# A change to a kernel

A Trainium2 kernel in Tile for eight cores. Each change is traced through the code before it is run; then its result is given, and at the end why.

## The inputs

From the reference program:

~~~python
D_MODEL = 1024
BATCH = 1
SEQ = 2048
DEPTH = 1
N_MEM = 256
GLA_HEADS = 4
GLA_DK = D_MODEL // 16
GLA_DV = D_MODEL // 8
GLA_RANK = 16
GLA_GATE_NORM = 16.0
GLA_CHUNK = 64
SB_HEADS = 4
SB_DH = D_MODEL // 16
SB_BLOCK = 128
SB_GROUPS = 8
MEM_HEADS = 4
MEM_DH = D_MODEL // 16
GLA_QK_W = GLA_HEADS * GLA_DK
GLA_V_W = GLA_HEADS * GLA_DV
SB_W = SB_HEADS * SB_DH
MEM_W = MEM_HEADS * MEM_DH
D_MIX = GLA_V_W + SB_W + MEM_W
SPLIT_NAMES = ("gla_q", "gla_k", "gla_v", "gla_gate", "gla_alpha",
               "sb_q", "sb_k", "sb_v", "sb_gate", "mem_q", "mem_gate")
SPLIT_SIZES = (GLA_QK_W, GLA_QK_W, GLA_V_W, GLA_V_W, GLA_RANK,
               SB_W, SB_W, SB_W, SB_W, MEM_W, MEM_W)
D_IN = 3088
ALPHA = (2.0 * DEPTH) ** 0.25
BETA = (8.0 * DEPTH) ** -0.25
LN_EPS = 1e-5
RMS_EPS = 1e-6
kernel_name = "gla_stickbreaking_memxattn_deepnorm_hybrid"
_drawn_inputs = setup_float32
def setup_float32(seed: int = 0) -> dict:
    key = jax.random.key(0)
    ks = jax.random.split(key, 10)
    x = jax.random.normal(ks[0], (BATCH, SEQ, D_MODEL), jnp.float32)
    mem = jax.random.normal(ks[1], (BATCH, N_MEM, D_MODEL), jnp.float32)
    col_scale = np.full((D_IN,), D_MODEL ** -0.5, np.float32)
    off = 0
    for name, n in zip(SPLIT_NAMES, SPLIT_SIZES):
        if name in ("gla_v", "sb_v"):
            col_scale[off:off + n] *= BETA
        off += n
    w_in = jax.random.normal(ks[2], (DEPTH, D_MODEL, D_IN), jnp.float32) * jnp.asarray(col_scale)
    w_alpha2 = jax.random.normal(ks[3], (DEPTH, GLA_RANK, GLA_QK_W), jnp.float32) * GLA_RANK ** -0.5
    b_alpha = 0.1 * jax.random.normal(ks[4], (DEPTH, GLA_QK_W), jnp.float32)
    gla_norm_w = 1.0 + 0.02 * jax.random.normal(ks[5], (DEPTH, GLA_DV), jnp.float32)
    mkv_scale = np.concatenate([np.full((MEM_W,), D_MODEL ** -0.5, np.float32),
                                np.full((MEM_W,), D_MODEL ** -0.5 * BETA, np.float32)])
    w_mem_kv = jax.random.normal(ks[6], (DEPTH, D_MODEL, 2 * MEM_W), jnp.float32) * jnp.asarray(mkv_scale)
    w_out = jax.random.normal(ks[7], (DEPTH, D_MIX, D_MODEL), jnp.float32) * (D_MIX ** -0.5 * BETA)
    ln_g = 1.0 + 0.02 * jax.random.normal(ks[8], (DEPTH, D_MODEL), jnp.float32)
    ln_b = 0.02 * jax.random.normal(ks[9], (DEPTH, D_MODEL), jnp.float32)
    return {"x": x, "mem": mem, "w_in": w_in, "w_alpha2": w_alpha2, "b_alpha": b_alpha,
            "gla_norm_w": gla_norm_w, "w_mem_kv": w_mem_kv, "w_out": w_out,
            "ln_g": ln_g, "ln_b": ln_b}
def setup_float32(seed=0):
    import zlib
    import numpy as np
    out = dict(_drawn_inputs(seed))
    spreads = {}
    factors = {'mem': 6.657,
     'b_alpha': 6.255,
     'gla_norm_w': 43.02,
     'w_mem_kv': 5.744,
     'ln_g': 8.984,
     'ln_b': 8.555}
    for name, (base, spread) in spreads.items():
        noise = np.random.default_rng([zlib.crc32(name.encode()), seed]).standard_normal(out[name].shape)
        drawn = base * np.exp(spread * noise) if base else spread * noise
        out[name] = __import__('jax').numpy.asarray(drawn.astype(out[name].dtype))
    for name, factor in factors.items():
        out[name] = (out[name] * factor).astype(out[name].dtype)
    return out
def setup_inputs():
    return {k: jnp.asarray(v).astype(jnp.bfloat16) for k, v in setup_float32(0).items()}
~~~

## The kernel

This version passes the check below.

~~~python
import numpy as np
import ml_dtypes
import concourse.bass as bass
import concourse.tile as tile
from concourse import mybir
from concourse.libnrt import PhysicalAddress, get_dma_mask_from_physical, logical_to_physical_core_id
BF = mybir.dt.bfloat16
F32 = mybir.dt.float32
AF = mybir.ActivationFunctionType
OP = mybir.AluOpType
AX = mybir.AxisListType
GROUPS = [list(range(8))]
ALPHA = 2.0 ** 0.25
LN_EPS = 1e-5
RMS_EPS = 1e-6
NARM = 512
ECLAMP = 2.35e17
def input_shard_spec():
    return {}
def _tables():
    bf = ml_dtypes.bfloat16
    k = np.arange(128)[:, None]
    j = np.arange(128)[None, :]
    ident = (k == j).astype(np.float32)
    incl = (k >= j).astype(np.float32)
    comp = (k < j).astype(np.float32)
    rms = np.full((128, 128), 1.0 / 128.0, np.float32)
    tri64 = ((k % 64) <= np.arange(64)[None, :]).astype(np.float32)
    cb = np.concatenate([ident, incl, comp, rms, tri64], axis=1).astype(bf)
    tri = (k < j).astype(np.float32)
    one = np.ones((128, 128), np.float32)
    zero = np.zeros((128, 128), np.float32)
    pm = np.stack([np.concatenate([zero, tri], 1), np.concatenate([tri, one], 1)]).astype(bf)
    cf = np.zeros((2, 128, 8), np.float32)
    cf[:, :64, 0] = 1.0 / 16.0
    cf[:, 64:, 0] = -1.0 / 16.0
    cf[:, :64, 1] = np.log(0.125)
    cf[:, 64:, 2] = 1.0
    cf[1, :, 3] = 1.0
    cf[:, :, 4] = RMS_EPS
    cf[:, :, 5] = LN_EPS
    return cb, pm, cf
def kernel(tc, ins, outs):
    nc = tc.nc
    POOL = mybir.EngineType.Pool
    out = outs[0]
    cb_np, pm_np, cf_np = _tables()
    cb_d = nc.inline_tensor(cb_np, name="cb_tab")
    pm_d = nc.inline_tensor(pm_np, name="pm_tab")
    cf_d = nc.inline_tensor(cf_np, name="cf_tab")
    pid = nc.partition_id()
    par = pid % 2
    hd = pid // 2
    x3 = ins["x"].rearrange("o (b s r) c -> (o s) r b c", s=2, r=128)
    w_in = ins["w_in"][0].rearrange("(kt p) c -> p kt c", p=128)
    with (
        tc.sbuf_pool(name="c", bufs=1) as cp,
        tc.sbuf_pool(name="wk", bufs=1) as wp,
        tc.psum_pool(name="ps", bufs=4) as pp,
        tc.psum_pool(name="psz", bufs=1) as pz,
        tc.psum_pool(name="psr", bufs=1) as pr,
    ):
        nc.scalar.preload_act_table_set("natural_log_exp_and_others")
        cb = cp.tile([128, 576], BF, name="cb")
        cf = cp.tile([128, 8], F32, name="cf")
        pm = cp.tile([128, 2, 128], BF, name="pm")
        xr = cp.tile([128, 8, 1024], BF, name="xr", tag="big")
        wT1 = cp.tile([128, 8, 128], BF, name="wT1")
        wT2 = cp.tile([128, 8, 128], BF, name="wT2")
        wT3 = cp.tile([128, 8, 128], BF, name="wT3")
        wT4 = cp.tile([128, 8, 128], BF, name="wT4")
        wT5 = cp.tile([128, 8, 128], BF, name="wT5")
        wR = cp.tile([128, 8, 192], BF, name="wR")
        wkv = cp.tile([128, 8, 128], BF, name="wkv")
        memr = cp.tile([128, 2, 1024], BF, name="memr")
        wout = cp.tile([128, 8, 1024], BF, name="wout")
        wa2 = cp.tile([128, 128], BF, name="wa2")
        nwb = cp.tile([128, 1], BF, name="nwb")
        lngb = cp.tile([128, 2, 1024], BF, name="lngb")
        xres = [cp.tile([128, 1024], BF, name=f"xres{g}") for g in range(2)]
        zt = cp.tile([128, 512], BF, name="zt")
        nc.vector.memset(zt[:], 0.0)
        zero128 = zt[:, 0:128]
        warm = pp.tile([128, 512], F32, name="warm", tag="ps")
        for i in range(14):
            nc.tensor.matmul(warm[:], zero128, zt[:], start=True, stop=True)
        nc.vector.memset(wT5[:, :, 64:128], 0.0)
        nc.vector.memset(wa2[:], 0.0)
        rmask_t = cp.tile([128, 8, 64], F32, name="rmask")
        nc.vector.memset(rmask_t[:], 1.0)
        nc.vector.memset(rmask_t[:, :, 0:1], 0.0)
        def wl(eng, dst, base, n):
            eng.dma_start(out=dst, in_=w_in[:, :, bass.ds(base + hd * n, n)])
        def xl(i):
            nc.sync.dma_start(
                out=xr[:, 2 * i:2 * i + 2, :],
                in_=x3[bass.ds(par, 1), :, 2 * i:2 * i + 2, :].rearrange("s r b c -> (s r) b c"),
            )
        nc.scalar.dma_start(out=cb[:], in_=cb_d[:])
        xl(0)
        wl(nc.scalar, wT1[:, :, 0:64], 1552, 64)
        wl(nc.scalar, wT1[:, :, 64:128], 1808, 64)
        xl(1)
        wl(nc.scalar, wR[:, :, 0:64], 2064, 64)
        wl(nc.sync, wR[:, :, 64:192], 512, 128)
        xl(2)
        xl(3)
        wl(nc.sync, wT5[:, :, 0:64], 2576, 64)
        nc.sync.dma_start(out=wT5[:, :, 64:80], in_=w_in[:, :, 1536:1552])
        nc.gpsimd.dma_start(out=pm[:], in_=pm_d[bass.ds(par, 1), :, :].rearrange("s p (a c) -> (s p) a c", a=2))
        nc.gpsimd.dma_start(out=cf[:], in_=cf_d[bass.ds(par, 1), :, :].rearrange("s p c -> (s p) c"))
        for e in range(2):
            nc.gpsimd.dma_start(
                out=wa2[64:80, e * 64:e * 64 + 64], in_=ins["w_alpha2"][0][:, bass.ds(hd * 64, 64)]
            )
            nc.gpsimd.dma_start(
                out=wa2[96:97, e * 64:e * 64 + 64], in_=ins["b_alpha"][0:1, bass.ds(hd * 64, 64)]
            )
        nc.gpsimd.dma_start(out=nwb[:], in_=ins["gla_norm_w"][0].rearrange("(p o) -> p o", o=1))
        def loads_b():
            wl(nc.sync, wT4[:, :, 0:64], 2320, 64)
            wl(nc.sync, wT4[:, :, 64:128], 2832, 64)
            nc.sync.dma_start(out=memr[:], in_=ins["mem"][0].rearrange("(t p) c -> p t c", p=128))
            wkv_v = ins["w_mem_kv"][0].rearrange("(kt p) c -> p kt c", p=128)
            for e in range(2):
                nc.sync.dma_start(
                    out=wkv[:, :, e * 64:e * 64 + 64], in_=wkv_v[:, :, bass.ds(e * 256 + hd * 64, 64)]
                )
            wl(nc.sync, wT3[:], 1024, 128)
            wl(nc.sync, wT2[:, :, 0:64], 0, 64)
            wl(nc.sync, wT2[:, :, 64:128], 256, 64)
        def loads_c():
            wo = ins["w_out"][0]
            wouv = wout[:].rearrange("p (h t) c -> p h t c", t=2)
            nc.sync.dma_start(out=wouv[0:64, :, 1, :], in_=wo[512:768, :].rearrange("(h p) c -> p h c", p=64))
            nc.sync.dma_start(out=wouv[64:128, :, 1, :], in_=wo[768:1024, :].rearrange("(h p) c -> p h c", p=64))
            nc.sync.dma_start(out=wouv[:, :, 0, :], in_=wo[0:512, :].rearrange("(h p) c -> p h c", p=128))
            for g in range(2):
                xg = ins["x"][0][g * 1024:g * 1024 + 1024, :].rearrange("(a s j e) c -> s e a j c", a=4, s=2, j=16,
                                                                        e=8)
                for e in range(2):
                    nc.sync.dma_start(out=xres[g][e * 64:e * 64 + 64, :],
                                      in_=xg[e, bass.ds(pid, 1), :, :, :].rearrange("e a j c -> (e a) j c"))
            nc.sync.dma_start(out=lngb[:, 0, :], in_=ins["ln_g"][0:1, :].broadcast_to([128, 1024]))
            nc.sync.dma_start(out=lngb[:, 1, :], in_=ins["ln_b"][0:1, :].broadcast_to([128, 1024]))
        ident = cb[:, 0:128]
        incl = cb[:, 128:256]
        comp = cb[:, 256:384]
        rmsm = cb[:, 384:512]
        tri64 = cb[:, 512:576]
        sgn = cf[:, 0:1]
        lnq = cf[:, 1:2]
        indk = cf[:, 2:3]
        sv = cf[:, 3:4]
        reps = cf[:, 4:5]
        leps = cf[:, 5:6]
        rmask = rmask_t[:].rearrange("p a b -> p (a b)")
        xT = [cp.tile([128, 8, 512], BF, name=f"xT{i}") for i in range(2)]
        qk = [cp.tile([128, 512], BF, name=f"qk{i}") for i in range(2)]
        vown = [cp.tile([128, 4, 128], BF, name=f"vown{i}") for i in range(2)]
        gv = [cp.tile([128, 4, 128], BF, name=f"gv{i}") for i in range(2)]
        kall = [cp.tile([128, 2, 512], BF, name=f"kall{i}") for i in range(2)]
        vall = [cp.tile([128, 2, 4, 128], BF, name=f"vall{i}") for i in range(2)]
        mqa = [cp.tile([128, 512], BF, name=f"mqa{i}") for i in range(2)]
        gg = [cp.tile([128, 512], BF, name=f"gg{i}") for i in range(2)]
        sg = [cp.tile([128, 512], BF, name=f"sg{i}") for i in range(2)]
        AT = [cp.tile([128, 4, 128], BF, name=f"AT{i}") for i in range(2)]
        kda = [cp.tile([128, 4, 128], BF, name=f"kda{i}") for i in range(2)]
        kdb = [cp.tile([128, 4, 128], BF, name=f"kdb{i}") for i in range(2)]
        ks = [cp.tile([128, 512], BF, name=f"ks{i}") for i in range(2)]
        qk1 = [cp.tile([128, 512], BF, name=f"qk1{i}") for i in range(2)]
        UDown = [cp.tile([64, 516], F32, name=f"UDown{i}") for i in range(2)]
        UDall = [cp.tile([64, 2, 516], F32, name=f"UDall{i}") for i in range(2)]
        Ua = [cp.tile([64, 4, 128], F32, name=f"Ua{i}") for i in range(2)]
        dch = [cp.tile([64, 4, 2], F32, name=f"dch{i}") for i in range(2)]
        Sp = [cp.tile([64, 5, 128], F32, name=f"Sp{i}") for i in range(2)]
        Sa = [cp.tile([128, 4, 128], BF, name=f"Sa{i}") for i in range(2)]
        Sb = [cp.tile([128, 4, 128], BF, name=f"Sb{i}") for i in range(2)]
        kmT = cp.tile([128, 256], BF, name="kmT")
        vm = cp.tile([128, 2, 128], BF, name="vm")
        memT = cp.tile([128, 8, 256], BF, name="memT")
        mix = [[cp.tile([128, 8, 64], BF, name=f"mix{i}_{t}") for t in range(2)] for i in range(2)]
        mrx = [[cp.tile([128, 512], BF, name=f"mrx{i}_{t}") for t in range(2)] for i in range(2)]
        fout = [cp.tile([128, 1024], BF, name=f"fout{i}") for i in range(2)]
        for i in range(2):
            eng = nc.vector if i == 0 else nc.gpsimd
            for t in (vown[i][:, :, 64:128], kall[i][64:128, :, :], AT[i][:], kda[i][:], kdb[i][:],
                      ks[i][64:128, :], Sa[i][64:128], Sb[i][64:128]):
                eng.memset(t, 0.0)
            nc.gpsimd.memset(mqa[i][96:128, :], 0.0)
            nc.gpsimd.memset(mqa[i][96:97, :], 1.0)
        nc.gpsimd.memset(kmT[64:128, :], 0.0)
        nc.gpsimd.memset(vm[:, :, 0:64], 0.0)
        nc.gpsimd.memset(Sp[0][:, 0, :], 0.0)
        def psb():
            return pp.tile([128, 512], F32, name="ps", tag="ps")
        def psb16(shape):
            return pp.tile(shape, BF, name="ps16", tag="ps")
        def target(arm, r):
            ph = logical_to_physical_core_id(arm.logical - arm.logical % 8 + r, arm.node_id_4)
            pa = PhysicalAddress.from_phys(ph, node_id=arm.node_id_4)
            return dict(pid=pa.pnc, routing_id=pa.rid, dma_engine_mask=get_dma_mask_from_physical(int(arm) % 128, ph))
        ecount = [0]
        def evac(out_ap, in_ap):
            ecount[0] += 1
            if ecount[0] % 2:
                nc.vector.tensor_copy(out_ap, in_ap)
            else:
                nc.scalar.copy(out_ap, in_ap)
        def x_transposes(hf):
            for b in range(4):
                ps = psb16([128, 8, 128])
                for kt in range(8):
                    nc.tensor.transpose(ps[:, kt, :], xr[:, hf * 4 + b, kt * 128:kt * 128 + 128], ident)
                evac(xT[hf][:, :, b * 128:b * 128 + 128], ps[:])
        def projT(w, hf):
            ps = psb()
            for kt in range(8):
                nc.tensor.matmul(ps[:], w[:, kt, :], xT[hf][:, kt, :], start=kt == 0, stop=kt == 7)
                if kt % 2 and kt < 7:
                    yield
            return ps
        def proj_qk(hf):
            ps = yield from projT(wT1, hf)
            nc.vector.tensor_copy(qk[hf][:], ps[:])
        def proj_v(hf):
            for b2 in range(2):
                ps = pp.tile([128, 2, 192], F32, name="psv", tag="ps")
                for b in range(2):
                    blk = b2 * 2 + b
                    for kt in range(8):
                        nc.tensor.matmul(ps[:, b, :], xT[hf][:, kt, blk * 128:blk * 128 + 128], wR[:, kt, :],
                                         start=kt == 0, stop=kt == 7)
                nc.vector.tensor_copy(vown[hf][:, b2 * 2:b2 * 2 + 2, 0:64], ps[:, :, 0:64])
                nc.scalar.copy(gv[hf][:, b2 * 2:b2 * 2 + 2, :], ps[:, :, 64:192])
        def pair_exchange(pairs, n):
            with tc.collective(replica_groups=GROUPS, shared_outs=[d[:] for d, _ in pairs], sems=1,
                               alternate_barrier_sems=True) as cc:
                (rv,) = cc.sems
                for arm in tc.SwitchCoreId([POOL], n=NARM):
                    r = arm.logical % 8
                    for dst in (r, r ^ 1):
                        t = target(arm, dst)
                        for dt, src in pairs:
                            np_ = src.shape[0]
                            d = dt[0:np_, r % 2]
                            cc.remote_dma(d, src, remote_sem=rv, **t)
                cc.wait_inc(rv, 16 * 2 * len(pairs), acquire=[d[:] for d, _ in pairs])
        def kv_exchange(hf):
            pair_exchange([(kall[hf], qk[hf][64:128, :]), (vall[hf], vown[hf][:])], 2)
        def proj_mqa(hf):
            ps = yield from projT(wT5, hf)
            nc.scalar.copy(mqa[hf][0:96, :], ps[0:96, :])
            yield
        def gate(w, hf, dst):
            ps = yield from projT(w, hf)
            t = wp.tile([128, 512], F32, name="gt")
            nc.scalar.activation(t[:], ps[:], AF.Exp, scale=-1.0)
            nc.vector.tensor_scalar_min(t[:], t[:], ECLAMP)
            nc.scalar.activation(t[:], t[:], AF.Ln, bias=1.0)
            nc.scalar.activation(t[:], t[:], AF.Exp, scale=-1.0)
            nc.vector.tensor_tensor(dst[hf][:], ps[:], t[:], op=OP.mult)
            yield
        def mixmul(hf, t, psl, src, gt):
            nc.vector.tensor_tensor(mix[hf][t][psl].rearrange("p S i -> p i S"),
                                    src[psl].rearrange("p (i S) -> p i S", S=8),
                                    gt[hf][psl].rearrange("p (i S) -> p i S", S=8), op=OP.mult)
        def mem_kv():
            for t in range(2):
                ps = psb16([128, 8, 128])
                for kt in range(8):
                    nc.tensor.transpose(ps[:, kt, :], memr[:, t, kt * 128:kt * 128 + 128], ident)
                evac(memT[:, :, t * 128:t * 128 + 128], ps[:])
                yield
            ps = pp.tile([128, 256], F32, name="pskm", tag="ps")
            for kt in range(8):
                nc.tensor.matmul(ps[:], wkv[:, kt, :], memT[:, kt, :], start=kt == 0, stop=kt == 7)
            nc.vector.tensor_copy(kmT[0:64, :], ps[0:64, :])
            yield
            ps = pp.tile([128, 2, 128], F32, name="psvm", tag="ps")
            for t in range(2):
                for kt in range(8):
                    nc.tensor.matmul(ps[:, t, :], memT[:, kt, t * 128:t * 128 + 128], wkv[:, kt, :],
                                     start=kt == 0, stop=kt == 7)
            nc.vector.tensor_copy(vm[:, :, 64:128], ps[:, :, 64:128])
            yield
        def mem_s(hf):
            pn = wp.tile([128, 4, 256], BF, name="pn")
            for b2 in range(2):
                ps = pp.tile([128, 2, 256], F32, name="pss", tag="ps")
                for b in range(2):
                    blk = b2 * 2 + b
                    nc.tensor.matmul(ps[:, b, :], mqa[hf][:, blk * 128:blk * 128 + 128], kmT[:], start=True, stop=True)
                mx = wp.tile([128, 2], F32, name="mx", bufs=2)
                nc.vector.tensor_reduce(mx[:], ps[:], axis=AX.X, op=OP.max)
                nmx = wp.tile([128, 2], F32, name="nmx", bufs=2)
                nc.vector.tensor_scalar_mul(nmx[:], mx[:], -0.125)
                sm = wp.tile([128, 2], F32, name="sm", bufs=2)
                pe = wp.tile([128, 2, 256], BF, name="pe")
                for b in range(2):
                    nc.scalar.activation(pe[:, b, :], ps[:, b, :], AF.Exp, bias=nmx[:, b:b + 1], scale=0.125,
                                         accum_out=sm[:, b:b + 1])
                rs = wp.tile([128, 2], F32, name="rs", bufs=2)
                nc.vector.reciprocal(rs[:], sm[:])
                for b in range(2):
                    nc.vector.tensor_scalar_mul(pn[:, b2 * 2 + b, :], pe[:, b, :], rs[:, b:b + 1])
            return pn
        def mem_t(hf, pn):
            pT = pp.tile([128, 2, 512], BF, name="pT", tag="ps")
            for b in range(4):
                for t in range(2):
                    nc.tensor.transpose(pT[:, t, b * 128:b * 128 + 128], pn[:, b, t * 128:t * 128 + 128], ident)
            pTs = wp.tile([128, 2, 512], BF, name="pTs")
            nc.vector.tensor_copy(pTs[:], pT[:])
            return pTs
        def mem_o(hf, pTs):
            po = psb()
            for t in range(2):
                nc.tensor.matmul(po[:], vm[:, t, :], pTs[:, t, :], start=t == 0, stop=t == 1)
            mixmul(hf, 1, slice(64, 128), po, sg)
        def gla_a(hf):
            pl = psb()
            nc.tensor.matmul(pl[:], wa2[:], mqa[hf][:], start=True, stop=True)
            ax = wp.tile([128, 512], F32, name="ax")
            nc.scalar.activation(ax[:], pl[:], AF.Abs)
            m0 = wp.tile([128, 512], F32, name="m0")
            nc.vector.tensor_scalar_min(m0[:], pl[:], 0.0)
            nc.scalar.activation(ax[:], ax[:], AF.Exp, scale=-1.0)
            nc.scalar.activation(ax[:], ax[:], AF.Ln, bias=1.0)
            nc.vector.tensor_tensor(m0[:], m0[:], ax[:], op=OP.subtract)
            G = wp.tile([128, 8, 64], F32, name="G")
            Gf = G[:].rearrange("p a b -> p (a b)")
            nc.vector.tensor_tensor_scan(Gf, rmask, m0[:], 0.0, op0=OP.mult, op1=OP.add)
            Tk = wp.tile([128, 8, 1], F32, name="Tk", bufs=2)
            nc.vector.tensor_scalar_mul(Tk[:], G[:, :, 63:64], indk)
            D1 = wp.tile([128, 8, 64], F32, name="D1")
            nc.gpsimd.tensor_tensor(D1[:], G[:], Tk[:].broadcast_to([128, 8, 64]), op=OP.subtract)
            D2 = wp.tile([128, 8, 64], F32, name="D2")
            nc.gpsimd.tensor_tensor(D2[:], G[:], G[:, :, 31:32].broadcast_to([128, 8, 64]), op=OP.subtract)
            nc.vector.tensor_scalar(D2[:], D2[:], -640.0, 640.0, op0=OP.max, op1=OP.min)
            nc.scalar.activation(D1[:], D1[:], AF.Exp, scale=sgn, bias=lnq)
            nc.scalar.activation(D2[:], D2[:], AF.Exp, scale=sgn, bias=lnq)
            nc.scalar.activation(dch[hf][:].rearrange("p b t -> p (b t)"), G[0:64, :, 63], AF.Exp, scale=1.0 / 16.0)
            return D1, D2
        def gla_b(hf, D1, D2):
            ps = yield from projT(wT2, hf)
            E1 = D1[:].rearrange("p a b -> p (a b)")
            E2 = D2[:].rearrange("p a b -> p (a b)")
            nc.vector.tensor_tensor(qk1[hf][:], ps[:], E1, op=OP.mult)
            q2 = wp.tile([128, 512], BF, name="q2")
            nc.vector.tensor_tensor(q2[:], ps[:], E2, op=OP.mult)
            nc.gpsimd.tensor_copy(ks[hf][0:64, :], q2[64:128, :])
            return q2
        def gla_c(hf, q2):
            pA = pp.tile([128, 4, 128], F32, name="pA", tag="ps")
            for b in range(4):
                sl = slice(b * 128, b * 128 + 128)
                nc.tensor.matmul(pA[:, b, :], ks[hf][:, sl], q2[:, sl], start=True, stop=True)
            for e in range(2):
                pr_ = slice(e * 64, e * 64 + 64)
                nc.vector.tensor_tensor(
                    AT[hf][pr_, :, e * 64:e * 64 + 64], pA[pr_, :, e * 64:e * 64 + 64],
                    tri64[pr_, :].unsqueeze(1).broadcast_to([64, 4, 64]), op=OP.mult)
            pk = psb16([128, 4, 128])
            for b in range(4):
                nc.tensor.transpose(pk[:, b, :], qk1[hf][:, b * 128:b * 128 + 128], ident)
            nc.vector.tensor_copy(kda[hf][0:64, :, 0:64], pk[0:64, :, 64:128])
            nc.vector.tensor_copy(kdb[hf][64:128, :, 0:64], pk[64:128, :, 64:128])
        def gla_d(hf):
            pU = pp.tile([128, 4, 128], F32, name="pU", tag="ps")
            for b in range(4):
                nc.tensor.matmul(pU[:, b, :], kda[hf][:, b, :], gv[hf][:, b, :], start=True, stop=True)
            nc.vector.tensor_copy(Ua[hf][:], pU[0:64])
            pV = pp.tile([128, 4, 128], F32, name="pV", tag="ps")
            for b in range(4):
                nc.tensor.matmul(pV[:, b, :], kdb[hf][:, b, :], gv[hf][:, b, :], start=True, stop=True)
            U = UDown[hf][:, 0:512].rearrange("p (b v) -> p b v", b=4)
            t = wp.tile([64, 4, 128], F32, name="ut")
            nc.gpsimd.tensor_tensor(t[:], Ua[hf][:], dch[hf][:, :, 1:2].broadcast_to([64, 4, 128]), op=OP.mult)
            nc.vector.tensor_tensor(U, t[:], pV[0:64], op=OP.add)
            nc.vector.tensor_tensor(UDown[hf][:, 512:516], dch[hf][:, :, 0], dch[hf][:, :, 1], op=OP.mult)
        def gla_state(hf):
            Ue = UDall[hf][:, 0, 0:512].rearrange("p (b v) -> p b v", b=4)
            Uo = UDall[hf][:, 1, 0:512].rearrange("p (b v) -> p b v", b=4)
            De = UDall[hf][:, 0, 512:516]
            Do = UDall[hf][:, 1, 512:516]
            Up = wp.tile([64, 4, 128], F32, name="Up")
            nc.gpsimd.tensor_tensor(Up[:], Ue, Do.unsqueeze(2).broadcast_to([64, 4, 128]), op=OP.mult)
            nc.gpsimd.tensor_tensor(Up[:], Up[:], Uo, op=OP.add)
            Dp = wp.tile([64, 4], F32, name="Dp", bufs=2)
            nc.gpsimd.tensor_tensor(Dp[:], De, Do, op=OP.mult)
            c1 = wp.tile([64, 4], F32, name="c1", bufs=2)
            nc.gpsimd.tensor_scalar(c1[:], De, 1.0, sv[0:64, :], op0=OP.subtract, op1=OP.mult)
            nc.gpsimd.tensor_scalar_add(c1[:], c1[:], 1.0)
            for p in range(4):
                last = Sp[1][:, 0, :] if (hf == 0 and p == 3) else Sp[hf][:, p + 1, :]
                nc.vector.scalar_tensor_tensor(last, Sp[hf][:, p, :], Dp[:, p:p + 1], Up[:, p, :],
                                               op0=OP.mult, op1=OP.add)
            t = wp.tile([64, 4, 128], F32, name="st")
            nc.gpsimd.tensor_tensor(t[:], Sp[hf][:, 0:4, :], c1[:].unsqueeze(2).broadcast_to([64, 4, 128]), op=OP.mult)
            so = wp.tile([64, 4, 128], F32, name="so")
            nc.vector.scalar_tensor_tensor(so[:], Ue, sv[0:64, :], t[:], op0=OP.mult, op1=OP.add)
            nc.gpsimd.tensor_copy(Sa[hf][0:64], so[:])
            t2 = wp.tile([64, 4, 128], F32, name="st2")
            nc.gpsimd.tensor_tensor(t2[:], so[:], dch[hf][:, :, 0:1].broadcast_to([64, 4, 128]), op=OP.mult)
            nc.gpsimd.tensor_tensor(Sb[hf][0:64], t2[:], Ua[hf][:], op=OP.add)
        def gla_out(hf):
            po = pp.tile([128, 512], F32, name="po", tag="ps")
            for b in range(4):
                sl = slice(b * 128, b * 128 + 128)
                nc.tensor.matmul(po[:, sl], gv[hf][:, b, :], AT[hf][:, b, :], start=True, stop=False, skip_group_check=True)
                for e, S in ((0, Sa), (1, Sb)):
                    s2 = slice(b * 128 + e * 64, b * 128 + e * 64 + 64)
                    nc.tensor.matmul(po[:, s2], S[hf][:, b, :], qk1[hf][:, s2], start=False, stop=e == 1,
                                     skip_group_check=True)
            sq = wp.tile([128, 512], BF, name="sq")
            nc.scalar.activation(sq[:], po[:], AF.Square)
            pq = psb()
            nc.tensor.matmul(pq[:], rmsm, sq[:], start=True, stop=True)
            rn = wp.tile([128, 512], F32, name="rn")
            nc.scalar.activation(rn[:], pq[:], AF.Ln, bias=reps)
            nc.scalar.activation(rn[:], rn[:], AF.Exp, scale=-0.5)
            on = wp.tile([128, 512], BF, name="on")
            nc.vector.scalar_tensor_tensor(on[:], po[:], nw32[:], rn[:], op0=OP.mult, op1=OP.mult)
            mixmul(hf, 0, slice(0, 128), on, gg)
        def sb_all():
            seq = [(g, p) for g in range(2) for p in range(4 * g + 3, -1, -1)]
            def zstep(g, p):
                kh, kb = p // 4, p % 4
                c0 = max(0, p - 4 * g) * 128
                ksl = slice(kb * 128, kb * 128 + 128)
                z = pz.tile([128, 2, 512], F32, name="z", tag="z")
                for e in range(2):
                    nc.tensor.matmul(z[:, e, c0:512], kall[kh][:, 1 - e, ksl], qk[g][:, c0:512], start=True, stop=True)
                ee = wp.tile([128, 2, 512], BF, name="ee", bufs=3)
                nc.scalar.activation(ee[:, :, c0:512], z[:, :, c0:512], AF.Exp, scale=0.125)
                nc.vector.tensor_scalar_min(ee[:, :, c0:512], ee[:, :, c0:512], ECLAMP)
                if p >= 4 * g:
                    nc.vector.tensor_tensor(ee[:, :, c0:c0 + 128], ee[:, :, c0:c0 + 128], pm[:], op=OP.mult)
                return ee
            def lnstep(g, p, ee):
                c0 = max(0, p - 4 * g) * 128
                sp = wp.tile([128, 2, 512], BF, name="sp", bufs=2)
                nc.scalar.activation(sp[:, :, c0:512], ee[:, :, c0:512], AF.Ln, bias=1.0)
                return sp
            ee = zstep(*seq[0])
            sp = lnstep(*seq[0], ee)
            yield
            for i, (g, p) in enumerate(seq):
                kh, kb = p // 4, p % 4
                c0 = max(0, p - 4 * g) * 128
                if p == 4 * g + 3:
                    run = pr.tile([128, 512], F32, name="run", tag="run")
                    nc.tensor.matmul(run[:], zero128, zt[:], start=True, stop=False, skip_group_check=True)
                    oacc = pr.tile([128, 512], F32, name="oacc", tag="oacc")
                    nc.tensor.matmul(oacc[:], zero128, zt[:], start=True, stop=False, skip_group_check=True)
                ww = wp.tile([128, 2, 512], BF, name="ww", bufs=2)
                def inc(e):
                    nc.tensor.matmul(run[:, c0:512], incl, sp[:, e, c0:512], start=False, stop=False,
                                     skip_group_check=True)
                    nc.scalar.activation(ww[:, e, c0:512], run[:, c0:512], AF.Exp, scale=-1.0)
                def cmp(e):
                    nc.tensor.matmul(run[:, c0:512], comp, sp[:, e, c0:512], start=False, stop=False,
                                     skip_group_check=True)
                def wmul(e):
                    nc.vector.tensor_tensor(ww[:, e, c0:512], ww[:, e, c0:512], ee[:, e, c0:512], op=OP.mult)
                def pv(e):
                    nc.tensor.matmul(oacc[:, c0:512], vall[kh][:, 1 - e, kb, :], ww[:, e, c0:512], start=False,
                                     stop=(p == 0 and e == 1), skip_group_check=True)
                inc(0)
                if i + 1 < len(seq):
                    ee2 = zstep(*seq[i + 1])
                wmul(0)
                yield
                cmp(0)
                inc(1)
                if i + 1 < len(seq):
                    sp2 = lnstep(*seq[i + 1], ee2)
                wmul(1)
                yield
                if p > 0:
                    cmp(1)
                pv(0)
                pv(1)
                if p == 0:
                    mixmul(g, 1, slice(0, 64), oacc, sg)
                    yield "done"
                else:
                    yield
                if i + 1 < len(seq):
                    ee, sp = ee2, sp2
        def mix_a2a(g, t):
            with tc.collective(replica_groups=GROUPS, shared_outs=[mrx[g][t][:]], sems=1) as cc:
                (rv,) = cc.sems
                n = cc.remote_dma_broadcast_einops(mrx[g][t][:], mix[g][t][:], remote_sem=rv,
                                                   rearrange="R p S i -> S p (R i)")
                cc.wait_inc(rv, n, acquire=[mrx[g][t][:]])
        def out_proj_t(g, t, pss, last):
            if pss is None:
                pss = [psb(), psb()]
            for n in range(2):
                for h in range(4):
                    nc.tensor.matmul(pss[n][:], mrx[g][t][:, h * 128:h * 128 + 128], wout[:, h * 2 + t, n * 512:n * 512 + 512],
                                     start=(last == 0 and h == 0), stop=(last == 1 and h == 3), skip_group_check=True)
                    if h % 2:
                        yield
            return pss
        def out_ln(g, pss):
            y = wp.tile([128, 1024], F32, name="y")
            st = wp.tile([128, 2, 6], F32, name="st6", bufs=2)
            for n in range(2):
                nsl = slice(n * 512, n * 512 + 512)
                nc.vector.scalar_tensor_tensor(y[:, nsl], xres[g][:, nsl], ALPHA, pss[n][:], op0=OP.mult, op1=OP.add)
                nc.vector.bn_stats(st[:, n, :], y[:, nsl])
            ag = wp.tile([128, 2], F32, name="ag", bufs=2)
            nc.vector.bn_aggr(ag[:], st[:].rearrange("p a b -> p (a b)"))
            rst = wp.tile([128, 1], F32, name="rst", bufs=2)
            nc.scalar.activation(rst[:], ag[:, 1:2], AF.Ln, bias=leps)
            nc.scalar.activation(rst[:], rst[:], AF.Exp, scale=-0.5)
            yn = wp.tile([128, 1024], BF, name="yn")
            for n in range(2):
                nsl = slice(n * 512, n * 512 + 512)
                nc.vector.tensor_scalar(yn[:, nsl], y[:, nsl], ag[:, 0:1], rst[:], op0=OP.subtract, op1=OP.mult)
                nc.vector.tensor_tensor(yn[:, nsl], yn[:, nsl], lngb[:, 0, nsl], op=OP.mult)
                nc.vector.tensor_tensor(fout[g][:, nsl], yn[:, nsl], lngb[:, 1, nsl], op=OP.add)
        def out_gather(g):
            fin = cp.tile([128, 8, 1024], BF, name="fin", tag="big")
            for e in range(2):
                psl = slice(e * 64, e * 64 + 64)
                with tc.collective(replica_groups=GROUPS, shared_outs=[fin[psl]], sems=1) as cc:
                    (rv,) = cc.sems
                    k = cc.remote_dma_broadcast_einops(fin[psl], fout[g][psl, :], remote_sem=rv,
                                                       repeat="R P F -> S P R F")
                    cc.wait_inc(rv, k, acquire=[fin[psl]])
                ov = out[0][g * 1024:g * 1024 + 1024, :].rearrange("(a s j e) c -> s a j (e c)", a=4, s=2, j=16)
                for q in range(2):
                    eng = nc.sync if q == 0 else nc.scalar
                    eng.dma_start(out=ov[e, 2 * q:2 * q + 2],
                                  in_=fin[e * 64 + q * 32:e * 64 + q * 32 + 32].rearrange("p r c -> p (r c)"))
        def run_all(gen):
            for _ in gen:
                pass
        nw32 = cp.tile([128, 1], F32, name="nw32")
        def fill():
            yield from gate(wT4, 0, sg)
            D1, D2 = gla_a(0)
            yield
            yield from mem_kv()
            yield from proj_mqa(1)
            q2 = yield from gla_b(0, D1, D2)
            yield from gate(wT3, 0, gg)
            pn = mem_s(0)
            yield
            gla_c(0, q2)
            yield
            D1, D2 = gla_a(1)
            yield from gate(wT4, 1, sg)
            gla_d(0)
            pair_exchange([(UDall[0], UDown[0][:])], 1)
            yield
            pTs = mem_t(0, pn)
            yield
            yield from gate(wT3, 1, gg)
            mem_o(0, pTs)
            yield
            q2 = yield from gla_b(1, D1, D2)
            pn = mem_s(1)
            yield
            gla_c(1, q2)
            yield
            nc.vector.tensor_copy(nw32[:], nwb[:])
            gla_state(0)
            pTs = mem_t(1, pn)
            yield
            gla_d(1)
            pair_exchange([(UDall[1], UDown[1][:])], 1)
            yield
            mem_o(1, pTs)
            yield
            mix_a2a(0, 1)
            gla_out(0)
            mix_a2a(0, 0)
            yield
            gla_state(1)
            pss0 = yield from out_proj_t(0, 1, None, 0)
            yield from out_proj_t(0, 0, pss0, 1)
            out_ln(0, pss0)
            out_gather(0)
            gla_out(1)
            yield
            mix_a2a(1, 0)
        with tc.manual_schedule(engines={mybir.EngineType.PE, mybir.EngineType.Pool, mybir.EngineType.SP}):
            x_transposes(0)
            run_all(proj_qk(0))
            proj_v(0)
            kv_exchange(0)
            nc.vector.tensor_copy(wT4[0:1, 0, 0:1], vown[0][0:1, 3, 0:1])
            loads_b()
            x_transposes(1)
            run_all(proj_mqa(0))
            run_all(proj_qk(1))
            proj_v(1)
            kv_exchange(1)
            nc.vector.tensor_copy(wout[0:1, 1, 0:1], kall[1][0:1, 0, 0:1])
            loads_c()
        F = fill()
        for _ in sb_all():
            for _ in range(2):
                next(F, None)
        run_all(F)
        pss1 = [psb(), psb()]
        run_all(out_proj_t(1, 0, pss1, 0))
        mix_a2a(1, 1)
        run_all(out_proj_t(1, 1, pss1, 1))
        out_ln(1, pss1)
        out_gather(1)
~~~

## The check

Each version is built for the chip and then run in the instruction-level simulator with its race detector on. The run must end, and the outputs must be finite and agree with the reference within bounds. A version can fail by a data race, a semaphore race, a deadlock, NaN or inf, wrong values, a read of memory that it has not written, or a refusal by the build. The simulator fills memory that was never written with NaN and refuses most reads of bytes that still belong to an earlier tile. Tile gives a tile its slot at its first write; tiles of one tag take their slots in the order in which the code first writes them, while other ready work may be reordered; a deadlock over slots is found when the kernel is built. The race detector takes semaphore waits and drains, with what follows from them, as order. Queue order serves between TensorE's matmuls and transposes, except in the row-tile case below; on another engine it does not order a compute instruction's write after an earlier compute instruction's read, whatever the distance. It also counts as data races, when nothing orders them, two engines on one PSUM bank and 32-partition quadrant, reads included; two matmuls from different row tiles of one tiling mode into one bank and quadrant; and two Pool instructions in which different Q7 cores both read or both write the same 16 partitions, the cores being counted from each operand's start partition. A wait on an engine's compute instruction covers its earlier compute instructions. Most reads of SBUF or PSUM bytes last written under another tensor's name are refused, padding included.

## Change 1, to the kernel above

~~~diff
--- before.py
+++ after.py
@@ -71,8 +71,8 @@
         wT4 = cp.tile([128, 8, 128], BF, name="wT4")
         wT5 = cp.tile([128, 8, 128], BF, name="wT5")
         wR = cp.tile([128, 8, 192], BF, name="wR")
-        wkv = cp.tile([128, 8, 128], BF, name="wkv")
-        memr = cp.tile([128, 2, 1024], BF, name="memr")
+        wkv = cp.tile([128, 8, 128], BF, name="wkv", tag="w0")
+        memr = cp.tile([128, 2, 1024], BF, name="memr", tag="m0")
         wout = cp.tile([128, 8, 1024], BF, name="wout")
         wa2 = cp.tile([128, 128], BF, name="wa2")
         nwb = cp.tile([128, 1], BF, name="nwb")
@@ -155,7 +155,8 @@
         reps = cf[:, 4:5]
         leps = cf[:, 5:6]
         rmask = rmask_t[:].rearrange("p a b -> p (a b)")
-        xT = [cp.tile([128, 8, 512], BF, name=f"xT{i}") for i in range(2)]
+        xTt = cp.tile([128, 2, 8, 512], BF, name="xT", tag="bigT")
+        xT = [xTt[:, i] for i in range(2)]
         qk = [cp.tile([128, 512], BF, name=f"qk{i}") for i in range(2)]
         vown = [cp.tile([128, 4, 128], BF, name=f"vown{i}") for i in range(2)]
         gv = [cp.tile([128, 4, 128], BF, name=f"gv{i}") for i in range(2)]
@@ -178,7 +179,7 @@
         Sb = [cp.tile([128, 4, 128], BF, name=f"Sb{i}") for i in range(2)]
         kmT = cp.tile([128, 256], BF, name="kmT")
         vm = cp.tile([128, 2, 128], BF, name="vm")
-        memT = cp.tile([128, 8, 256], BF, name="memT")
+        memT = cp.tile([128, 8, 256], BF, name="memT", tag="m1")
         mix = [[cp.tile([128, 8, 64], BF, name=f"mix{i}_{t}") for t in range(2)] for i in range(2)]
         mrx = [[cp.tile([128, 512], BF, name=f"mrx{i}_{t}") for t in range(2)] for i in range(2)]
         fout = [cp.tile([128, 1024], BF, name=f"fout{i}") for i in range(2)]
@@ -314,28 +315,26 @@
             nc.vector.tensor_copy(pTs[:], pT[:])
             return pTs
         def mem_o(hf, pTs):
-            po = psb()
             for t in range(2):
-                nc.tensor.matmul(po[:], vm[:, t, :], pTs[:, t, :], start=t == 0, stop=t == 1)
-            mixmul(hf, 1, slice(64, 128), po, sg)
+                nc.tensor.matmul(oaccs[hf][:], vm[:, t, :], pTs[:, t, :], start=False, stop=False,
+                                 skip_group_check=True)
         def gla_a(hf):
             pl = psb()
             nc.tensor.matmul(pl[:], wa2[:], mqa[hf][:], start=True, stop=True)
             ax = wp.tile([128, 512], F32, name="ax")
             nc.scalar.activation(ax[:], pl[:], AF.Abs)
             m0 = wp.tile([128, 512], F32, name="m0")
-            nc.vector.tensor_scalar_min(m0[:], pl[:], 0.0)
             nc.scalar.activation(ax[:], ax[:], AF.Exp, scale=-1.0)
             nc.scalar.activation(ax[:], ax[:], AF.Ln, bias=1.0)
-            nc.vector.tensor_tensor(m0[:], m0[:], ax[:], op=OP.subtract)
+            nc.vector.scalar_tensor_tensor(m0[:], pl[:], 0.0, ax[:], op0=OP.min, op1=OP.subtract)
             G = wp.tile([128, 8, 64], F32, name="G")
             Gf = G[:].rearrange("p a b -> p (a b)")
             nc.vector.tensor_tensor_scan(Gf, rmask, m0[:], 0.0, op0=OP.mult, op1=OP.add)
             Tk = wp.tile([128, 8, 1], F32, name="Tk", bufs=2)
             nc.vector.tensor_scalar_mul(Tk[:], G[:, :, 63:64], indk)
-            D1 = wp.tile([128, 8, 64], F32, name="D1")
+            D1 = wp.tile([128, 8, 64], F32, name="D1", bufs=2)
             nc.gpsimd.tensor_tensor(D1[:], G[:], Tk[:].broadcast_to([128, 8, 64]), op=OP.subtract)
-            D2 = wp.tile([128, 8, 64], F32, name="D2")
+            D2 = wp.tile([128, 8, 64], F32, name="D2", bufs=2)
             nc.gpsimd.tensor_tensor(D2[:], G[:], G[:, :, 31:32].broadcast_to([128, 8, 64]), op=OP.subtract)
             nc.vector.tensor_scalar(D2[:], D2[:], -640.0, 640.0, op0=OP.max, op1=OP.min)
             nc.scalar.activation(D1[:], D1[:], AF.Exp, scale=sgn, bias=lnq)
@@ -349,7 +348,7 @@
             nc.vector.tensor_tensor(qk1[hf][:], ps[:], E1, op=OP.mult)
             q2 = wp.tile([128, 512], BF, name="q2")
             nc.vector.tensor_tensor(q2[:], ps[:], E2, op=OP.mult)
-            nc.gpsimd.tensor_copy(ks[hf][0:64, :], q2[64:128, :])
+            nc.scalar.copy(ks[hf][0:64, :], q2[64:128, :])
             return q2
         def gla_c(hf, q2):
             pA = pp.tile([128, 4, 128], F32, name="pA", tag="ps")
@@ -370,7 +369,7 @@
             pU = pp.tile([128, 4, 128], F32, name="pU", tag="ps")
             for b in range(4):
                 nc.tensor.matmul(pU[:, b, :], kda[hf][:, b, :], gv[hf][:, b, :], start=True, stop=True)
-            nc.vector.tensor_copy(Ua[hf][:], pU[0:64])
+            nc.scalar.copy(Ua[hf][:], pU[0:64])
             pV = pp.tile([128, 4, 128], F32, name="pV", tag="ps")
             for b in range(4):
                 nc.tensor.matmul(pV[:, b, :], kdb[hf][:, b, :], gv[hf][:, b, :], start=True, stop=True)
@@ -408,7 +407,10 @@
             po = pp.tile([128, 512], F32, name="po", tag="ps")
             for b in range(4):
                 sl = slice(b * 128, b * 128 + 128)
-                nc.tensor.matmul(po[:, sl], gv[hf][:, b, :], AT[hf][:, b, :], start=True, stop=False, skip_group_check=True)
+                m = nc.tensor.matmul(po[:, sl], gv[hf][:, b, :], AT[hf][:, b, :], start=True, stop=False,
+                                     skip_group_check=True)
+                if b == 0:
+                    after_sb(m)
                 for e, S in ((0, Sa), (1, Sb)):
                     s2 = slice(b * 128 + e * 64, b * 128 + e * 64 + 64)
                     nc.tensor.matmul(po[:, s2], S[hf][:, b, :], qk1[hf][:, s2], start=False, stop=e == 1,
@@ -423,6 +425,12 @@
             on = wp.tile([128, 512], BF, name="on")
             nc.vector.scalar_tensor_tensor(on[:], po[:], nw32[:], rn[:], op0=OP.mult, op1=OP.mult)
             mixmul(hf, 0, slice(0, 128), on, gg)
+        oaccs = []
+        last = [None]
+        def after_sb(inst):
+            if last[0] is not None:
+                tc.add_manual_dep(inst.ins, last[0].ins.name, mybir.DependencyInfo(
+                    mybir.DependencyClass.Sync, mybir.DependencyReason.DATA), reason="order")
         def sb_all():
             seq = [(g, p) for g in range(2) for p in range(4 * g + 3, -1, -1)]
             def zstep(g, p):
@@ -434,9 +442,13 @@
                     nc.tensor.matmul(z[:, e, c0:512], kall[kh][:, 1 - e, ksl], qk[g][:, c0:512], start=True, stop=True)
                 ee = wp.tile([128, 2, 512], BF, name="ee", bufs=3)
                 nc.scalar.activation(ee[:, :, c0:512], z[:, :, c0:512], AF.Exp, scale=0.125)
-                nc.vector.tensor_scalar_min(ee[:, :, c0:512], ee[:, :, c0:512], ECLAMP)
+                c1 = c0
                 if p >= 4 * g:
-                    nc.vector.tensor_tensor(ee[:, :, c0:c0 + 128], ee[:, :, c0:c0 + 128], pm[:], op=OP.mult)
+                    c1 = c0 + 128
+                    nc.vector.scalar_tensor_tensor(ee[:, :, c0:c1], ee[:, :, c0:c1], ECLAMP, pm[:],
+                                                   op0=OP.min, op1=OP.mult)
+                if c1 < 512:
+                    nc.vector.tensor_scalar_min(ee[:, :, c1:512], ee[:, :, c1:512], ECLAMP)
                 return ee
             def lnstep(g, p, ee):
                 c0 = max(0, p - 4 * g) * 128
@@ -453,6 +465,7 @@
                     run = pr.tile([128, 512], F32, name="run", tag="run")
                     nc.tensor.matmul(run[:], zero128, zt[:], start=True, stop=False, skip_group_check=True)
                     oacc = pr.tile([128, 512], F32, name="oacc", tag="oacc")
+                    oaccs.append(oacc)
                     nc.tensor.matmul(oacc[:], zero128, zt[:], start=True, stop=False, skip_group_check=True)
                 ww = wp.tile([128, 2, 512], BF, name="ww", bufs=2)
                 def inc(e):
@@ -465,7 +478,7 @@
                 def wmul(e):
                     nc.vector.tensor_tensor(ww[:, e, c0:512], ww[:, e, c0:512], ee[:, e, c0:512], op=OP.mult)
                 def pv(e):
-                    nc.tensor.matmul(oacc[:, c0:512], vall[kh][:, 1 - e, kb, :], ww[:, e, c0:512], start=False,
+                    last[0] = nc.tensor.matmul(oacc[:, c0:512], vall[kh][:, 1 - e, kb, :], ww[:, e, c0:512], start=False,
                                      stop=(p == 0 and e == 1), skip_group_check=True)
                 inc(0)
                 if i + 1 < len(seq):
@@ -483,7 +496,7 @@
                 pv(0)
                 pv(1)
                 if p == 0:
-                    mixmul(g, 1, slice(0, 64), oacc, sg)
+                    mixmul(g, 1, slice(0, 128), oacc, sg)
                     yield "done"
                 else:
                     yield
@@ -506,7 +519,7 @@
                         yield
             return pss
         def out_ln(g, pss):
-            y = wp.tile([128, 1024], F32, name="y")
+            y = cp.tile([128, 1024], F32, name=f"y{g}", tag=f"m{g}")
             st = wp.tile([128, 2, 6], F32, name="st6", bufs=2)
             for n in range(2):
                 nsl = slice(n * 512, n * 512 + 512)
@@ -517,78 +530,82 @@
             rst = wp.tile([128, 1], F32, name="rst", bufs=2)
             nc.scalar.activation(rst[:], ag[:, 1:2], AF.Ln, bias=leps)
             nc.scalar.activation(rst[:], rst[:], AF.Exp, scale=-0.5)
-            yn = wp.tile([128, 1024], BF, name="yn")
+            yn = cp.tile([128, 1024], BF, name=f"yn{g}", tag="w0")
             for n in range(2):
                 nsl = slice(n * 512, n * 512 + 512)
                 nc.vector.tensor_scalar(yn[:, nsl], y[:, nsl], ag[:, 0:1], rst[:], op0=OP.subtract, op1=OP.mult)
                 nc.vector.tensor_tensor(yn[:, nsl], yn[:, nsl], lngb[:, 0, nsl], op=OP.mult)
                 nc.vector.tensor_tensor(fout[g][:, nsl], yn[:, nsl], lngb[:, 1, nsl], op=OP.add)
-        def out_gather(g):
-            fin = cp.tile([128, 8, 1024], BF, name="fin", tag="big")
-            for e in range(2):
-                psl = slice(e * 64, e * 64 + 64)
-                with tc.collective(replica_groups=GROUPS, shared_outs=[fin[psl]], sems=1) as cc:
-                    (rv,) = cc.sems
-                    k = cc.remote_dma_broadcast_einops(fin[psl], fout[g][psl, :], remote_sem=rv,
-                                                       repeat="R P F -> S P R F")
-                    cc.wait_inc(rv, k, acquire=[fin[psl]])
-                ov = out[0][g * 1024:g * 1024 + 1024, :].rearrange("(a s j e) c -> s a j (e c)", a=4, s=2, j=16)
-                for q in range(2):
-                    eng = nc.sync if q == 0 else nc.scalar
-                    eng.dma_start(out=ov[e, 2 * q:2 * q + 2],
-                                  in_=fin[e * 64 + q * 32:e * 64 + q * 32 + 32].rearrange("p r c -> p (r c)"))
+        def gather_sends(cc, sems, fin, g):
+            for arm in tc.SwitchCoreId([POOL], n=NARM):
+                r = arm.logical % 8
+                t = target(arm, 0)
+                for q in range(4):
+                    cc.remote_dma(fin[q * 32:q * 32 + 32, r, :], fout[g][q * 32:q * 32 + 32, :],
+                                  remote_sem=sems[q], **t)
+        def gather_waits(cc, sems, fin):
+            for arm in tc.SwitchCoreId([POOL], n=NARM):
+                if arm.logical % 8 == 0:
+                    base = arm.logical - arm.logical % 8
+                    for q in range(4):
+                        n = 0
+                        for r in range(8):
+                            me = logical_to_physical_core_id(base + r, arm.node_id_4)
+                            n += bin(get_dma_mask_from_physical(me, int(arm) % 128)).count("1")
+                        cc.wait_inc(sems[q], n, acquire=[fin[q * 32:q * 32 + 32]])
+        def out_write(g, fin):
+            ov = out[0][g * 1024:g * 1024 + 1024, :].rearrange("(a s j e) c -> s a j (e c)", a=4, s=2, j=16)
+            for q in range(4):
+                eng = nc.sync if q % 2 == 0 else nc.scalar
+                eng.dma_start(out=ov[q // 2, 2 * (q % 2):2 * (q % 2) + 2],
+                              in_=fin[q * 32:q * 32 + 32].rearrange("p r c -> p (r c)"))
         def run_all(gen):
             for _ in gen:
                 pass
         nw32 = cp.tile([128, 1], F32, name="nw32")
         def fill():
+            DA = gla_a(0)
             yield from gate(wT4, 0, sg)
-            D1, D2 = gla_a(0)
-            yield
             yield from mem_kv()
-            yield from proj_mqa(1)
-            q2 = yield from gla_b(0, D1, D2)
+            DB = gla_a(1)
+            q2 = yield from gla_b(0, *DA)
+            pn0 = mem_s(0)
+            yield
             yield from gate(wT3, 0, gg)
-            pn = mem_s(0)
-            yield
             gla_c(0, q2)
-            yield
-            D1, D2 = gla_a(1)
-            yield from gate(wT4, 1, sg)
             gla_d(0)
             pair_exchange([(UDall[0], UDown[0][:])], 1)
             yield
-            pTs = mem_t(0, pn)
-            yield
-            yield from gate(wT3, 1, gg)
+            pTs = mem_t(0, pn0)
+            yield
+            q2 = yield from gla_b(1, *DB)
             mem_o(0, pTs)
             yield
-            q2 = yield from gla_b(1, D1, D2)
-            pn = mem_s(1)
-            yield
+            pn1 = mem_s(1)
+            yield
+            yield from gate(wT4, 1, sg)
             gla_c(1, q2)
+            gla_d(1)
+            pair_exchange([(UDall[1], UDown[1][:])], 1)
             yield
             nc.vector.tensor_copy(nw32[:], nwb[:])
             gla_state(0)
-            pTs = mem_t(1, pn)
-            yield
-            gla_d(1)
-            pair_exchange([(UDall[1], UDown[1][:])], 1)
-            yield
-            mem_o(1, pTs)
-            yield
             mix_a2a(0, 1)
             gla_out(0)
             mix_a2a(0, 0)
             yield
+            pTs = mem_t(1, pn1)
+            yield
+            mem_o(1, pTs)
+            yield
+            yield from gate(wT3, 1, gg)
             gla_state(1)
-            pss0 = yield from out_proj_t(0, 1, None, 0)
+            gla_out(1)
+            pss0 = [psb(), psb()]
+            yield from out_proj_t(0, 1, pss0, 0)
             yield from out_proj_t(0, 0, pss0, 1)
             out_ln(0, pss0)
-            out_gather(0)
-            gla_out(1)
-            yield
-            mix_a2a(1, 0)
+            yield
         with tc.manual_schedule(engines={mybir.EngineType.PE, mybir.EngineType.Pool, mybir.EngineType.SP}):
             x_transposes(0)
             run_all(proj_qk(0))
@@ -600,17 +617,35 @@
             run_all(proj_mqa(0))
             run_all(proj_qk(1))
             proj_v(1)
+            run_all(proj_mqa(1))
             kv_exchange(1)
             nc.vector.tensor_copy(wout[0:1, 1, 0:1], kall[1][0:1, 0, 0:1])
             loads_c()
+        fin0 = cp.tile([128, 8, 1024], BF, name="fin0", tag="big")
+        for q in range(8):
+            nc.vector.memset(fin0[:, q, :], 0.0)
         F = fill()
         for _ in sb_all():
             for _ in range(2):
                 next(F, None)
         run_all(F)
+        fin1 = cp.tile([128, 8, 1024], BF, name="fin1", tag="bigT")
+        for q in range(8):
+            nc.vector.memset(fin1[:, q, :], 0.0)
+        with tc.collective(replica_groups=GROUPS, shared_outs=[mrx[1][0][:], mrx[1][1][:], fin0[:]], sems=6) as cc:
+            for t in range(2):
+                if t == 1:
+                    gather_sends(cc, cc.sems[2:], fin0, 0)
+                n = cc.remote_dma_broadcast_einops(mrx[1][t][:], mix[1][t][:], remote_sem=cc.sems[t],
+                                                   rearrange="R p S i -> S p (R i)")
+                cc.wait_inc(cc.sems[t], n, acquire=[mrx[1][t][:]])
+            gather_waits(cc, cc.sems[2:], fin0)
+        out_write(0, fin0)
         pss1 = [psb(), psb()]
         run_all(out_proj_t(1, 0, pss1, 0))
-        mix_a2a(1, 1)
         run_all(out_proj_t(1, 1, pss1, 1))
         out_ln(1, pss1)
-        out_gather(1)
+        with tc.collective(replica_groups=GROUPS, shared_outs=[fin1[:]], sems=4, alternate_barrier_sems=True) as cc:
+            gather_sends(cc, cc.sems, fin1, 1)
+            gather_waits(cc, cc.sems, fin1)
+        out_write(1, fin1)
~~~

### Trace

1. Hunks in order.
 - `wkv`, `memr`, `memT` get tags `w0`, `m0`, `m1` in the `bufs=1` pool.
 - `xT` becomes one tile under tag `bigT` with two views.
 - `mem_o` accumulates into `oaccs[hf]` instead of its own `ps` bank.
 - `gla_a` fuses min and subtract; `D1`, `D2` get two slots.
 - The `ks` copy and the `Ua` copy move to ScalarE.
 - `gla_out` gets a manual edge, and `after_sb`, `oaccs`, `last` appear.
 - `zstep` fuses clamp and mask.
 - `mixmul` in `sb_all` covers 128 partitions.
 - `y`, `yn` take tags `m{g}` and `w0`.
 - `out_gather` is replaced by sends to core 0, waits on core 0, and `out_write`.
 - `fill` is reordered, and `proj_mqa(1)` moves into the manual part.
 - The tail has `fin0`, `fin1`, a six-semaphore collective and a four-semaphore one.

2. Slots. `wkv` is 8·128·2 = 2048 B, and so is `yn`. `memr` is 4096 B, and `y0` is 1024·4 = 4096 B. `memT` is 4096 B, like `y1`. `xT` is 16384 B, like `fin1`; `fin0` takes `xr`'s 16384 B as the old `fin` did. Growth is 2·2048 for `D1`, `D2`; `y` and `yn` free 6144, so space falls. First-write order within each tag: `memr` in `loads_b` then `y0`; `memT` then `y1`; `wkv`, `yn0`, `yn1`; `xT` then `fin1` after `run_all(F)`, past the last `projT`. None waits on a later tile's reader.

3. Is `oaccs[hf]` filled before `mem_o`, and does `mem_o` come before its reader? `projT` yields three times, `gate` 4, `mem_kv` 4, `gla_b` 3. Running count: gate 4, `mem_kv` 8, `gla_b(0)` 11, `mem_s(0)` 12, gate 16, exchange 17, `mem_t(0)` 18, `gla_b(1)` 21. So `mem_o(0)` runs in `next` number 22. `sb_all` yields once, then three times per step; the mixmul of g=0 is issued ahead of yield 13, when 24 `next` calls have run. 22 ≤ 24, so `mem_o(0)` precedes it in code, by two calls. `oaccs[0]` is appended between yields 1 and 2; `next` 22 follows yield 11.

4. For g=1: `mem_s(1)` 23, gate 27, exchange 28, the two a2a calls 29, `mem_t(1)` 30, `mem_o(1)` in `next` 31, after yield 16. `oaccs[1]` is appended at i=4, between yields 13 and 14. The g=1 mixmul comes ahead of yield 37. `mix_a2a(0,1)`, in `next` 29, follows the g=0 mixmul. `sg[0]` is complete by call 5 and `sg[1]` by call 28. Fill ends near yield 22.

5. Do the bits in `oacc` allow the added matmuls? The opening `zero128` matmul has `start=True` over 512 columns and 128 output partitions, so it writes zeros and sets every bit. The Trainium skill's PSUM page says a matmul without that flag adds where the bit is set. `mem_o` uses `start=False` over `oaccs[hf][:]`, so it adds. Nothing else in that bank uses `start=True`. Rows: `vm[:, :, 0:64]` is zero, so rows 0–63 gain 0; `vown[:, :, 64:128]` is zero and is exchanged into `vall`, so pv adds 0 to rows 64–127. The full-height mixmul with `sg`, whose rows 64–127 come from `wT4[:, :, 64:128]`, gives the former product. `stop=True` on the last pv has no effect on hardware, by the same page.

6. Could the coupling deadlock? pv at i=5 now follows `mem_o(1)`, which follows `mem_t(1)` and, through `ps` slots, `gla_out(0)`. `gla_out(0)` needs `Sa[0]` from the `UDall[0]` exchange and, by the manual edge, `last[0]`. At `next` 29, after yield 15, the newest pv is that of i=3, as i=4's pv comes between yields 15 and 16. For `gla_out(1)` in `next` 36, after yield 18, it is i=4's. Both are earlier instructions, and neither needs a later `ps` bank. `oacc` for g=1 waits for the g=0 mixmul, whose inputs are all issued earlier. The code passes the later instruction as the first argument; read as "depends on the named one", no cycle results. Banks: ps 4, z 2, run 1, oacc 1, eight as before.

7. Single-slot tiles in the new order. `q2`: made by call 12, read in `gla_c(0)` at 17, rewritten after 21. `pn`: made at 12, read at 18, rewritten at 23. `pTs`: made at 18, read at 22, rewritten at 30. `DA` and `DB` overlap, and two slots hold them. `gla_a(1)` needs `mqa[1]`, now written by `run_all(proj_mqa(1))` before fill; its rows 96–127 are memset earlier.

8. Operands. `scalar_tensor_tensor(m0, pl, 0.0, ax)` has one PSUM tensor, within the rule of one. In `zstep`, `ee[:, :, c0:c1]` is [128,2,128], as is `pm`; an inf is clamped to 2.35e17 before the mask, so no inf·0. At p=4g+3, c0=384, c1=512 and the second clamp is skipped; at p=4g, c0=0 and it covers 128:512; off the diagonal c1=c0. `scalar.copy` to `ks[0:64]` from `q2[64:128]` starts both sides on quadrant boundaries; the Trainium skill does not say that ScalarE refuses different input and output starts. `Ua` copies PSUM to SBUF, which ScalarE may do.

9. Gather to core 0. Each core sends `fin[q*32:q*32+32, r, :]` with semaphore q. On core 0 the count sums over r the set bits of `get_dma_mask_from_physical(me, int(arm) % 128)`. The sender passes the same function its own id and core 0's, in the same source–target order. `pair_exchange` waits 16 per DMA; is that a conflict? Only if neighbour masks are not sixteen bits. The DMA page says each participating engine posts one, which a mask popcount expresses; the function's body is not printed. Each semaphore has one total, from one use, so no partial sum meets the wait.

10. Are remote writes ordered against the memsets? `fin0` and `fin1` are in `shared_outs`, so the ready signal follows the memset. They also make every byte written under the new name, so cores 1–7, which receive nothing, read zeros in `out_write`. Their `out` is therefore zero; which core's output is compared is not printed. The memsets matter only if those copies are not judged. `out_write` index: q=0..3 gives `ov[q//2, 2*(q%2):...]`, the old e and q pair with the same partitions.

11. Barriers. In the six-semaphore block every core sends its a2a before each wait and waits for all peers on both `t`, so nobody leaves before all entered. The closing collective, where seven cores wait for no data, uses alternate barrier semaphores and nothing follows it. Core 0 has consumed all six semaphores by then. `gather_sends` reads `fout[0]`, written by `out_ln(0)` in fill. No wait precedes the send that meets it.

12. Weighing. The riskiest access is `mem_o(0)` into `oaccs[0]`, closed by the count 22 ≤ 24 and by the opening zero matmul. Remaining doubts are the mask count and the zero outputs of cores 1–7, both resting on unseen lines. No fault follows from the printed lines, so the forecast is a pass.

Verdict before the run: it passes the check (chance of passing: 75 in 100).

### Result

The version passed the check.

## Why change 1 passed

A near version read memory that it had not written, or went out of bounds:

~~~text
concourse.bass_interp.WorkerFailure: Worker process crashed during simulation: 2 (exit code 1), 4 (exit code 1), 5 (exit code 1), 6 (exit code 1), 8 (exit code 1)
Worker 2 raised RuntimeError: Attempt to read data for sbuf tensor fin0_7327 (id: 184) accessed memory that's potentially conflicting with
- xr_120 (line 67, id: 9)
(The other workers' errors are in this exception's `raised`, and on stderr.)
~~~

From that version to this one:

~~~diff
--- before.py
+++ after.py
@@ -622,4 +622,7 @@
             nc.vector.tensor_copy(wout[0:1, 1, 0:1], kall[1][0:1, 0, 0:1])
             loads_c()
+        fin0 = cp.tile([128, 8, 1024], BF, name="fin0", tag="big")
+        for q in range(8):
+            nc.vector.memset(fin0[:, q, :], 0.0)
         F = fill()
         for _ in sb_all():
@@ -627,6 +630,7 @@
                 next(F, None)
         run_all(F)
-        fin0 = cp.tile([128, 8, 1024], BF, name="fin0", tag="big")
         fin1 = cp.tile([128, 8, 1024], BF, name="fin1", tag="bigT")
+        for q in range(8):
+            nc.vector.memset(fin1[:, q, :], 0.0)
         with tc.collective(replica_groups=GROUPS, shared_outs=[mrx[1][0][:], mrx[1][1][:], fin0[:]], sems=6) as cc:
             for t in range(2):
~~~

Only core 0 receives the gather: `gather_sends` takes `t = target(arm, 0)`, while `out_write(0, fin0)` reads `fin0` on all eight cores. `fin0` has `tag="big"`, the slot that `xr` filled with the input. On the other seven cores nothing would write `fin0` before that read.

The near version lacked the memsets. Worker 2's message refuses a read of `fin0` bytes "potentially conflicting with" `xr`; five workers crashed, and the errors of the other four are not printed. How workers map to cores is not printed; they are likely among the cores that receive nothing. The passing version declares `fin0` before `F = fill()` and runs `nc.vector.memset(fin0[:, q, :], 0.0)` for eight q, 8·1024 elements per partition, so the whole tile is written under its own name on every core. `shared_outs` lists `fin0[:]`. `fin1`, in the slot of `xT`, gets the same eight memsets; the near version lacked these too, but the printed error names only `fin0`.

The count is no obstacle there: only core 0's arm announces it, and the join pads the other arms. The rule comes from the check's text and the message: most reads of bytes last written under another tensor's name are refused. The other risky change, `mem_o` adding into `oaccs[hf]`, holds because the opening `zero128` matmul sets the bits and call 22 precedes the g=0 `mixmul`, issued after 24 calls.

On a chip. No chip run of this version is shown, and a pass in the simulator leaves that open.

The trace in hindsight. The forecast was right. Step 10 decided it with "every byte written under the new name". The counts of steps 3, 4, 6 and 7 recompute as written.

Step 10, "matter only if those copies are not judged", is false: without the memsets the near run crashes, whatever is judged.

Step 11, "waits for all peers on both `t`", is false: `cc.wait_inc` here executes nothing; later accesses of `mrx[1][t]` wait. "Core 0 has consumed all six semaphores by then" is false likewise: the four `fin0` counts hold later accesses such as `out_write(0, fin0)`.

Step 12 ranked `mem_o(0)` riskiest; the near run failed at `fin0`. Step 9 rested on the unprinted mask function, step 10 on the unprinted choice of output. The pass settles both for the simulator.

To carry over. When a gather is narrowed to one core while every core still reads the destination, check that the cores receiving nothing write every byte of it under its own name, above all if its tag reuses an earlier tile's slot.
